# A change to a kernel

A Trainium2 kernel in raw Bass for eight cores. Each change is traced through the code before it is run; then its result is given, and at the end why.

## The inputs

From the reference program:

~~~python
D_MODEL = 1024
BATCH = 1
SEQ = 512
DEPTH = 1
HEAD_DIM = 64
ATTN_SCALE = HEAD_DIM ** -0.5
NSA_HEADS = 8
NSA_KV = 2
NSA_REP = NSA_HEADS // NSA_KV
NSA_WIDTH = NSA_HEADS * HEAD_DIM
CMP_LEN = 32
CMP_STRIDE = 16
CMP_HIDDEN = 256
SEL_LEN = 64
SEL_TOPN = 8
NSA_WINDOW = 512
SWA_HEADS = 8
SWA_KV = 2
SWA_REP = SWA_HEADS // SWA_KV
SWA_WIDTH = SWA_HEADS * HEAD_DIM
SWA_WINDOW = 128
Q_BLOCK = 128
D_FF = 2816
FFN_RES = 0.5
RMS_EPS = 1e-6
NEG_INF = -1e30
SEL_BONUS = 1e4
IN_SIZES = (NSA_WIDTH, 2 * NSA_KV * HEAD_DIM, 2 * NSA_KV * HEAD_DIM, 2 * NSA_KV * HEAD_DIM,
            3 * NSA_HEADS, SWA_WIDTH, 2 * SWA_KV * HEAD_DIM, 2 * D_MODEL)
IN_WIDTH = NSA_WIDTH + 6 * NSA_KV * HEAD_DIM + 3 * NSA_HEADS + SWA_WIDTH + 2 * SWA_KV * HEAD_DIM + 2 * D_MODEL
kernel_name = "hybrid_nsa_swa_sink_macaron_adaln"
_drawn_inputs = setup_inputs
def setup_inputs(seed: int = 0) -> dict:
    key = jax.random.key(seed)
    ks = jax.random.split(key, 25)
    L, D = DEPTH, D_MODEL
    def nrm(k, shape, scale):
        return jax.random.normal(k, shape, jnp.float32) * scale
    return {
        "x": nrm(ks[0], (BATCH, SEQ, D), 1.0),
        "c": nrm(ks[1], (BATCH, D), 1.0),
        "w_ada": nrm(ks[2], (L, D, 9 * D), D ** -0.5),
        "b_ada": nrm(ks[3], (L, 9 * D), 0.01),
        "g_ffn1": 1.0 + nrm(ks[4], (L, D), 0.02),
        "w1_gate": nrm(ks[5], (L, D, D_FF), D ** -0.5),
        "w1_up": nrm(ks[6], (L, D, D_FF), D ** -0.5),
        "w1_down": nrm(ks[7], (L, D_FF, D), D_FF ** -0.5),
        "g_mix": 1.0 + nrm(ks[8], (L, D), 0.02),
        "w_in": nrm(ks[9], (L, D, IN_WIDTH), D ** -0.5),
        "cmp_pos_k": nrm(ks[10], (L, CMP_LEN, HEAD_DIM), 0.1),
        "cmp_w1_k": nrm(ks[11], (L, CMP_LEN, HEAD_DIM, CMP_HIDDEN), (CMP_LEN * HEAD_DIM) ** -0.5),
        "cmp_w2_k": nrm(ks[12], (L, CMP_HIDDEN, HEAD_DIM), CMP_HIDDEN ** -0.5),
        "cmp_pos_v": nrm(ks[13], (L, CMP_LEN, HEAD_DIM), 0.1),
        "cmp_w1_v": nrm(ks[14], (L, CMP_LEN, HEAD_DIM, CMP_HIDDEN), (CMP_LEN * HEAD_DIM) ** -0.5),
        "cmp_w2_v": nrm(ks[15], (L, CMP_HIDDEN, HEAD_DIM), CMP_HIDDEN ** -0.5),
        "sinks": nrm(ks[16], (L, SWA_KV, SWA_REP), 1.0),
        "w_up_a": nrm(ks[17], (L, NSA_WIDTH, D), NSA_WIDTH ** -0.5),
        "w_up_b": nrm(ks[18], (L, SWA_WIDTH, D), SWA_WIDTH ** -0.5),
        "w_out": nrm(ks[19], (L, D, D), D ** -0.5),
        "g_ffn2": 1.0 + nrm(ks[20], (L, D), 0.02),
        "w2_gate": nrm(ks[21], (L, D, D_FF), D ** -0.5),
        "w2_up": nrm(ks[22], (L, D, D_FF), D ** -0.5),
        "w2_down": nrm(ks[23], (L, D_FF, D), D_FF ** -0.5),
        "g_final": 1.0 + nrm(ks[24], (D,), 0.02),
    }
def setup_inputs(seed=0):
    import zlib
    import numpy as np
    out = dict(_drawn_inputs(seed))
    spreads = {}
    factors = {'b_ada': 4.536,
     'g_ffn1': 6.8,
     'g_mix': 7.871,
     'cmp_pos_k': 8.0,
     'cmp_pos_v': 33.032,
     'g_ffn2': 7.691,
     'g_final': 8.091,
     'sinks': 8.0}
    for name, (base, spread) in spreads.items():
        noise = np.random.default_rng([zlib.crc32(name.encode()), seed]).standard_normal(out[name].shape)
        drawn = base * np.exp(spread * noise) if base else spread * noise
        out[name] = __import__('jax').numpy.asarray(drawn.astype(out[name].dtype))
    for name, factor in factors.items():
        out[name] = (out[name] * factor).astype(out[name].dtype)
    return out
~~~

## The kernel

This version passes the check below. Parts that the changes do not touch are left out, as marked.

~~~python
import math
from contextlib import ExitStack
import numpy as np
import concourse.bass as bass
from concourse import mybir
F32 = mybir.dt.float32
F32R = mybir.dt.float32r
I32 = mybir.dt.int32
ALU = mybir.AluOpType
ACT = mybir.ActivationFunctionType
AX = mybir.AxisListType
CORES = 8
P = 128
D = 1024
DT = D // P
T = 512
QT = T // P
OWN = T // CORES
OWN0 = T - OWN
FF = 2816
FT = FF // P
GROUPS = FT // 2
DH = 64
HEADS = 8
KV = 2
REP = HEADS // KV
PAIRS = HEADS // 2
CMP_LEN, CMP_STRIDE = 32, 16
NCB = T // CMP_STRIDE
HID_C = 256
# ... lines 31 to 37 left out
X_TILES = 2
HT = T // 2
V_G, V_SLOPE, V_SINK, V_FLAG = 72, 104, 108, 112
V_END = 113
B_ALL, B_SWA, B_CMP = 0, T, T + 2 * P
# ... lines 43 to 49 left out
FIRST = 4
FIRST_W = FIRST * 2 * P
SLICES = 5
# ... lines 53 to 56 left out
K_TILES = ["kc", "vc", "ks", "kw", "kb"]
KTS = len(K_TILES)
CH = 512
# ... lines 60 to 62 left out
SLOTS = 14
def block_names(name, words):
    return [f"{name}_{i}" for i in range(words // SLOT)]
CW1 = {c: block_names(f"cw1_{c}", CMP_LEN // 2 * HID_C) for c in "kv"}
Q = block_names("q", DT * 2 * CH)
GM = [block_names(f"gate_{c}", DT * D) for c in "ab"]
UP = [block_names(f"up_{c}", REP * D) for c in "ab"]
OUT = block_names("out", DT * D)
GU = [block_names(f"gu{c}", DT * 2 * chunk_width(c)) for c in range(CHUNKS)]
DN = [block_names(f"dn{c}", chunk_width(c) // P * D) for c in range(CHUNKS)]
STREAM = Q + GM[0] + [n for both in zip(CW1["k"], CW1["v"]) for n in both] + GM[1] + UP[0] + UP[1] + OUT + GU[0]
# ... lines 74 to 101 stand in the diff
    n = [0]
    def step(by=1):
        n[0] += by
        return n[0]
    return step
def split_terms(hi_a, lo_a, hi_b, lo_b):
    return ((hi_a, hi_b), (lo_a, hi_b), (hi_a, lo_b))
def allocate(nc, ctx):
# ... lines 110 to 112 left out
    def at(name, shape, dt, kb):
        return nc.alloc_sbuf_tensor_at(name, shape, dt, offset=base + int(kb * 1024))
# ... lines 115 to 119 left out
    k.at, k.sem = at, sem
    k.bank = [ctx.enter_context(nc.psum_tensor(f"bank{i}", [P, 512], F32)) for i in range(8)]
# ... lines 122 to 136 left out
    k.fac = at("factor", [P, 4, PAIRS], F32, 49.875)
# ... lines 138 to 140 left out
    k.idF = at("identF", [P, P], F32, 50.5)
    k.cw2 = at("cmp_w2", [P, 2, 2, DH], F32, 51)
# ... lines 143 to 153 left out
    k.hidh = at("f1_hid_hi", [P, 4, T], F32R, 106)
    k.hidl = at("f1_hid_lo", [P, 4, T], F32R, 114)
    k.sil = at("f1_sil", [P, 2, T], F32, 122)
    k.hid = at("f1_hid", [P, 2, T], F32, 126)
    k.ada = at("ada_ring", [P, ADA_RING, D], F32, 130)
    k.cbc = at("c_broadcast", [P, D], F32, 146)
# ... lines 160 to 170 stand in the diff
    k.sq1 = at("sq1", [P, 4, T], F32, 90)
    k.sum1 = at("sq1_sum", [P, T], F32, 98)
    k.y1 = [at(f"y1_{j}", [P, T], F32, kb) for j, kb in enumerate((106, 108, 110))]
# ... lines 174 to 180 stand in the diff
    k.blk = at("cmp_blocks", [P, 2, CMP_LEN // 2, KV, NCB], F32, 142)
    k.ge = at("gelu", [P, 4, HID_C], F32, 122)
# ... lines 183 to 196 stand in the diff
    k.mgT = at("merged_T", [P, QT, 2, OWN], F32, 13)
    k.sil2 = at("f2_sil", [OWN, 2, CH], F32, 122)
    k.hid2 = at("f2_hid", [OWN, 2, CH], F32, 126)
    k.hidT2 = at("f2_hid_T", [P, 2, CH // P, OWN], F32, 130)
    k.sq = at("own_squares", [P, DT, OWN], F32, 132)
    k.xn = at("own_xn", [P, DT, OWN], F32, 134)
    k.out = at("own_out", [P, DT, OWN], F32, 136)
    k.hg = at("own_h_gained", [P, DT, OWN], F32, 138)
    k.slot = [at(f"stream_slot{j}", [P, SLOT], F32, kb)
              for j, kb in enumerate(PLACE_KB)]
    return k
def norm_buffers(k, sq, total, y, ss, bc):
    s, at = Record(), k.at
    s.sq = at("sq2", [P, 4, HT], F32, sq)
    s.sum = at("sq_sum2", [P, HT], F32, total)
    s.y = [at(f"y2_{j}", [P, HT], F32, kb) for j, kb in enumerate(y)]
    s.s_sq, s.s_sum, s.s_sqmm, s.s_chain = (k.sem(f"n2_{x}") for x in ("sq", "sum", "sqmm", "chain"))
    s.s_rstd, s.s_bc, s.s_y = (k.sem(f"n2_{x}") for x in ("rstd", "bc", "y"))
    s.s_uh, s.s_ul = (k.sem(f"n2_{x}") for x in ("uh", "ul"))
    s.ss, s.bc = [k.bank[i] for i in ss], [k.bank[i] for i in bc]
    return s
OWN_HALF, PAST_HALF = 0, 1
def tokens_of(half):
    return slice(HT, T) if half == OWN_HALF else slice(0, HT)
def norm_scalar_square(k, s, act, t, half):
# ... lines 222 to 225 left out
    k.nc.scalar.activation(s.sq[:, t % 4], k.hT[:, t, tokens_of(half)], ACT.Square).then_inc(s.s_sq, 1)
# ... lines 227 to 246 left out
        mm = k.nc.tensor.matmul(s.bc[half][:, q * P:(q + 1) * P], k.rstd[:, column:column + 1].to_broadcast([P, P]),
                                k.idF[:, :], start=True, stop=True)
# ... lines 249 to 267 left out
def norm_power(k, pool, mean, rstd, ready, n, done):
    pool.wait_ge(ready, n)
    parts, cols = rstd.shape
    k.nc.gpsimd.tensor_tensor(rstd, mean, k.minus_half[0:parts, 0:cols], ALU.pow).then_inc(done, 1)
def split_hi(k, act, hi, raw, done):
    k.nc.scalar.activation(hi, raw, ACT.Copy).then_inc(done, 1)
def split_lo(builder, lo, raw, hi, done):
    builder.tensor_tensor(lo, raw, hi.bitcast(F32), ALU.subtract).then_inc(done, 1)
def build(nc, a):
    with ExitStack() as ctx:
        k = allocate(nc, ctx)
        S = k.sem
        bank = k.bank
        n2 = k.norm2
        s_vec, s_c, s_consts, s_idf, s_ones = S("vec_in"), S("c_in"), S("consts_in"), S("identity_in"), S("ones_set")
# ... lines 283 to 290 left out
        s_slice_in = [S(f"first_or_early_slot_in{j}") for j in range(SLICES)]
        s_slice_hi, s_slice_lo, s_step = S("first_hi"), S("first_lo"), S("first_step")
        bank_ss1, bank_bc1 = bank[7], bank[6]
        s_mod1, s_mod = S("mod1_ready"), S("mod_ready")
        pair = lambda name: [S(f"f1_{name}{s}") for s in range(2)]
        s_raw_gu, s_gu_hi, s_gu_lo = pair("gu_in"), pair("gu_hi"), pair("gu_lo")
        s_gate, s_up, s_sil = pair("gate"), pair("up"), pair("silu")
        s_hid, s_hid_hi, s_hid_lo = pair("hid"), pair("hid_hi"), pair("hid_lo")
# ... lines 299 to 306 stand in the diff
            return before + sum(signal_of(place) == first for place in PLACE[:i + 1])
        s_used = S("slot_used")
        s_k, s_k_out, s_v, s_v_out = S("k_projected"), S("k_copied"), S("v_projected"), S("v_copied")
        s_uo, s_ho = S("u_own"), S("h_own")
        s_blk = S("cmp_blocks")
        s_q_out, s_qT, s_qT_out = S("q_copied"), S("q_turned"), S("qT_copied")
        s_gn, s_gn_out = S("nsa_gates_projected"), S("nsa_gates")
        s_gx, s_th, s_ge, s_geT, s_geT_out = (S(x) for x in ("gelu_x", "gelu_tanh", "gelu", "gelu_turned",
                                                             "geluT_copied"))
        s_c2, s_c2_out = S("cmp_out"), S("cmp_copied")
        BR = ("kw", "ks", "kb", "kc")
        s_sc, s_add, s_max = S("scores"), S("scores_biased"), S("scores_maximum")
        s_exp, s_fac, s_p = S("exp"), S("factor"), S("weighted")
        upto = lambda b, p=PAIRS: PAIRS * BR.index(b) + p
# ... lines 321 to 339 left out
        def wait_product(eng, name):
            eng.wait_ge(s_used, item[name] + 1)
        def wait_weights(pe, name):
            i = item[name]
            pe.wait_ge(s_slot[PLACE[i]], 16 * loads_until(i))
        GLAST = GROUPS - 1
        EARLY_KEYS = 6
# ... lines 347 to 353 stand in the diff
        K_DONE = {"kb": 1, "kc": 2, "vc": 3, "ks": 4, "kw": 5}
        ada_of_group = [[], [], list(range(ADA_GATE, ADA_GATE + ADA_PER_GROUP))]
# ... lines 356 to 361 stand in the diff
        def gu_parts(g, s):
            return [x[:, s] for x in k.gu]
        def dn_parts(g):
# ... lines 365 to 376 left out
        def copy_pT(copy, b, p):
            g, pr = p // 2, p % 2
            n, rows = key_tiles(b), NCB if b == "kc" else P
            src = bank[5 + turned[b, p] % 2][0:rows, 0:n * P].rearrange("k (t c) -> k t c", t=n)
            cols = slice(pr * P, (pr + 1) * P)
# ... lines 382 to 389 left out
        with nc.Block() as block:
            @block.sync
            def _(sp):
# ... lines 393 to 405 left out
                def load_dn(g):
                    if g == GLAST:
                        sp.wait_ge(s_up[0], GROUPS)
                        sp.wait_ge(s_dn_hi, 2 * g)
                    elif g == 0:
                        sp.wait_ge(s_ss1, 1)
                    elif g == 1:
                        sp.wait_ge(s_up[1], 2)
                    elif g == 2:
                        sp.wait_ge(s_dn_mm, DT)
                    else:
                        sp.wait_ge(s_dn_mm, DT * g)
# ... lines 418 to 420 left out
                def load_stream(i):
                    j = PLACE[i]
                    if FREED_BY[i]:
                        sp.wait_ge(s_used, FREED_BY[i])
                    elif j == ADA_A:
                        sp.wait_ge(s_ada_used, len(ADA_ORDER))
                    elif j == 0:
                        sp.wait_ge(s_up[0], GROUPS)
                    elif j == U_A:
                        if i < P_FIRST:
                            sp.wait_ge(s_up[1], GROUPS)
                        else:
                            sp.wait_ge(s_y, 1)
                    elif j == P_A:
                        sp.wait_ge(s_pT, turned["kw", PAIRS - 1])
                    elif j == P_B:
                        sp.wait_ge(s_pT, turned["ks", PAIRS - 1])
                    elif j == 2:
# ... lines 439 to 448 stand in the diff
                    tiles = slice(part * X_TILES, (part + 1) * X_TILES)
                    sp.dma_start(k.hT[:, tiles], a.xT[part]).then_inc(s_x[part], 16)
                for kt in range(DT):
                    load_ada(2 * kt)
                    load_ada(2 * kt + 1)
                    if kt == 0:
                        sp.dma_start(k.vec[:, :], a.vec).then_inc(s_vec, 16)
# ... lines 456 to 462 left out
                for g in range(2, GROUPS):
# ... lines 464 to 471 left out
                    if g == 2:
                        for dst, src in ((k.cw2[:, :, :, :], a.cw2), (k.cpos[:, :, :], a.cpos),
                                         (k.wgn[:, :, :], a.wgn), (k.tab[:, :], a.tab)):
                            sp.dma_start(dst, src).then_inc(s_consts, 16)
                    if g < GLAST:
                        load_gu(g + 1, 1)
# ... lines 478 to 484 stand in the diff
                        load_stream(0)
                    load_dn(g)
                for i in range(1, len(STREAM)):
                    load_stream(i)
                sp.wait_ge(s_h3, 3)
                sp.dma_start(a.out.rearrange("(t p) n -> p t n", p=P), k.out[:, :, :]).then_inc(s_store, 16)
                sp.wait_ge(s_store, 16)
            @block.gpsimd
            def _(pool):
                G = nc.gpsimd
                G.memset(k.ones_row[:, :], 1.0).then_inc(s_ones, 1)
                G.memset(k.ones[:, :], 1.0).then_inc(s_ones, 1)
                G.memset(k.minus_half[:, :], -0.5).then_inc(s_ones, 1)
                pool.wait_ge(s_ones, 3)
                norm_power(k, pool, k.mean[:, :], k.rstd[:, :], s_chain1, 1, s_rstd1)
                def power2(half):
                    cols = slice(half * HT // P, (half + 1) * HT // P)
                    norm_power(k, pool, k.mean[:, cols], k.rstd[:, cols], n2.s_chain, half + 1, n2.s_rstd)
                power2(OWN_HALF)
# ... lines 504 to 522 stand in the diff
                norm_power(k, pool, k.mean[0:OWN, 0:1], k.rstd[0:OWN, 0:1], n3.s_chain, 1, n3.s_rstd)
                pool.wait_ge(s_h3, 2)
                G.tensor_tensor(k.hg[:, :, :], k.ho[:, :, :], wide(k.vec[:, V_G + 3 * DT:V_G + 4 * DT]), ALU.mult)\
                    .then_inc(n4.s_u, 1)
                norm_power(k, pool, k.mean[0:OWN, 0:1], k.rstd[0:OWN, 0:1], n4.s_chain, 1, n4.s_rstd)
            @block.scalar
            def _(act):
                A = nc.scalar
                act.dma_start(k.idF[:, :], a.ident).then_inc(s_idf, 16)
# ... lines 532 to 540 left out
                def slice_hi(kt):
                    act.wait_ge(s_slice_in[kt % SLICES], (kt // SLICES + 1) * 16)
                    split_hi(k, act, k.first[1][:, kt % SLICES], k.first[0][:, kt % SLICES], s_slice_hi)
                def gu_hi(g, s):
                    act.wait_ge(s_raw_gu[s], (g - 1) * 16)
                    raw, hi, _ = gu_parts(g, s)
                    split_hi(k, act, hi, raw, s_gu_hi[s])
                def dn_hi(g):
                    raw, hi, _ = dn_parts(g)
                    if g == GLAST:
                        act.wait_ge(s_up[1], GROUPS)
# ... lines 552 to 589 left out
                for g in range(3, GROUPS):
# ... lines 591 to 594 left out
                    if g < GLAST:
                        gu_hi(g + 1, 0)
                    hid_hi(g, 1)
# ... lines 598 to 607 stand in the diff
                    norm_scalar_square(k, n2, act, t, half)
                for t in range(DT):
                    square2(OWN_HALF, t)
                for t in range(DT):
                    norm_high(k, n2, act, t, OWN_HALF)
# ... lines 613 to 616 left out
                act.wait_ge(s_dn_mm, DT * GROUPS + DT)
# ... lines 618 to 622 left out
                def keys_out(name):
                    act.wait_ge(s_k, K_DONE[name])
                    width = T if name != "kb" else HT
                    A.activation(k.kT[name][:, :], bank[K_BANK[K_TILES.index(name)]][:, 0:width], ACT.Copy).then_inc(s_k_out, 1)
                def values_out(tt):
                    act.wait_ge(s_v, V_ORDER.index(tt) + 1)
                    n = 2 if tt < 2 else 3
                    A.activation(k.v[:, tt, 0:n].rearrange("p b c -> p (b c)"), bank[V_BANK[tt]][:, 0:n * P],
                                 ACT.Copy).then_inc(s_v_out, 1)
                def merge_gate_out(x):
                    wait_product(act, GM[x][-1])
                    A.activation(k.gm[x][:, :], bank[GM_BANK[x]][:, :], ACT.Sigmoid).then_inc(s_gm_out, 1)
# ... lines 635 to 638 left out
                act.wait_ge(s_qT, 1)
                A.activation(k.qT[:, :, :, :].rearrange("p s m i -> p m s i"),
                             bank[3][:, :].rearrange("p (m s i) -> p m s i", m=REP, s=2), ACT.Copy).then_inc(s_qT_out, 1)
                keys_out("kw")
# ... lines 643 to 648 stand in the diff
                def exps(b, places=range(PAIRS)):
                    for n in places:
                        p = pair_order(b)[n]
                        act.wait_ge(s_max, upto(b, n + 1))
                        if b == "kb" and n == 0:
                            act.wait_ge(s_nmin, 1)
                        x = BR.index(b)
                        A.activation(k.s[b][:, p], k.s[b][:, p], ACT.Exp, bias=k.nmax[:, x, p:p + 1],
                                     accum_out=k.den[:, x, p:p + 1]).then_inc(s_exp, 1)
                    if b == "kb":
                        act.wait_ge(s_den, 1)
                        A.activation(k.sink_exp[:, :], k.sink_exp[:, :], ACT.Exp).then_inc(s_sexp, 1)
                def pT_out(b, pairs=range(PAIRS)):
                    for p in pairs:
                        act.wait_ge(s_pT, turned[b, p])
                        copy_pT(A.copy, b, p).then_inc(s_pT_out, 1)
# ... lines 665 to 685 stand in the diff
                for x in range(2):
                    act.wait_ge(s_y, x + 1)
                    A.activation(k.y[:, x].rearrange("p m i -> p (m i)"), bank[x][:, 0:2 * P], ACT.Copy)\
# ... lines 689 to 693 left out
                def rows_out(name, done):
                    wait_product(act, name)
                    for cols in row_halves:
                        A.activation(k.rows[:, cols], bank[6][:, cols], ACT.Copy).then_inc(done, 1)
                rows_out(OUT[-1], s_o_out)
                def own_squares(o, h_done):
                    for h in range(2):
                        act.wait_ge(h_done, h + 1)
                        tiles = slice(h * QT, (h + 1) * QT)
                        A.activation(k.sq[:, tiles], k.ho[:, tiles], ACT.Square).then_inc(o.s_sq, 1)
                own_squares(n3, s_h2)
                A.activation(k.warm[:, :], k.ones[:, :], ACT.Silu)
                for c in range(CHUNKS):
# ... lines 707 to 710 left out
                    A.activation(k.sil2[:, c % 2, 0:w], bank[2 + c % 2][0:OWN, 0:w], ACT.Silu).then_inc(s_sil2, 1)
# ... lines 712 to 718 left out
            def _(dve):
# ... lines 720 to 744 left out
                def slice_lo(kt):
                    dve.wait_ge(s_slice_hi, kt + 1)
                    raw, hi, lo = (x[:, kt % SLICES] for x in k.first)
                    split_lo(V, lo, raw, hi, s_slice_lo)
                def gu_lo(g, s):
                    dve.wait_ge(s_gu_hi[s], g - 1)
                    raw, hi, lo = gu_parts(g, s)
                    split_lo(V, lo, raw, hi, s_gu_lo[s])
                def dn_lo(g):
                    raw, hi, lo = dn_parts(g)
# ... lines 755 to 829 left out
                for g in range(3, GROUPS):
# ... lines 831 to 845 left out
                        add_down(g - 1, m)
                    if g < GLAST:
                        gu_lo(g + 1, 1)
# ... lines 849 to 855 stand in the diff
                        dve.wait_ge(s_mod, 3)
                        for x in (1, 2):
                            V.scalar_tensor_tensor(k.gain[:, x], k.mod[:, (3 * x + 1) * DT:(3 * x + 2) * DT], 1.0,
                                                   k.vec[:, V_G + x * DT:V_G + (x + 1) * DT], ALU.add, ALU.mult)
                        V.tensor_copy(k.gate[:, 1], k.mod[:, 5 * DT:6 * DT])
                        V.tensor_scalar(k.gate[:, 2], k.mod[:, 8 * DT:], 0.5, None, ALU.mult).then_inc(s_mod, 1)
                def add_last(half, m):
                    u, cols = half * DT + m, tokens_of(half)
                    dve.wait_ge(s_dn_mm, GLAST * DT + u + 1)
                    V.scalar_tensor_tensor(k.hT[:, m, cols], bank[LAST_BANKS[u % len(LAST_BANKS)]][:, 0:HT],
                                           k.gate[:, 0, m:m + 1], k.hT[:, m, cols], ALU.mult, ALU.add).then_inc(s_bank, 1)
                def mean2(half):
                    dve.wait_ge(n2.s_sqmm, half + 1)
# ... lines 869 to 881 left out
                dve.wait_ge(n2.s_bc, 1)
# ... lines 883 to 907 left out
                for c in range(2):
                    dve.wait_ge(s_k, K_DONE[K_TILES[c]])
                    for g in range(KV):
                        for par in range(2):
                            half = slice(par * DH, (par + 1) * DH)
                            dst, pos = k.blk[half, c, :, g], k.cpos[half, c]
                            rows = bank[c][g * DH:(g + 1) * DH, :]
# ... lines 915 to 943 left out
                def biased(b, places=range(PAIRS)):
                    i = BR.index(b)
                    lo, w = {"kw": (B_ALL, T), "ks": (B_ALL, T), "kb": (B_SWA, 2 * P), "kc": (B_CMP, NCB)}[b]
# ... lines 947 to 1039 left out
            def _(pe):
                M = nc.tensor.matmul
                def gate_up(g, s, kts, parts=(0, 1)):
                    _, hi, lo = gu_parts(g, s)
# ... lines 1044 to 1051 left out
                def down(g):
                    _, hi, lo = dn_parts(g)
# ... lines 1054 to 1068 left out
                def down_last(half, m):
                    _, hi, lo = k.dn_last
                    u, cols, w = half * DT + m, tokens_of(half), slice(m * P, (m + 1) * P)
# ... lines 1072 to 1118 left out
                def first_product(kt, f, part, j):
                    _, hi, lo = (x[:, kt % SLICES] for x in k.first)
# ... lines 1121 to 1123 left out
                tiles = [(f, part) for f in range(FIRST) for part in range(2)]
# ... lines 1125 to 1159 left out
                for m in range(DT):
                    if m == 2:
                        norm_tensor_sums(k, n2, pe, 0)
                    if m == 6:
# ... lines 1164 to 1186 stand in the diff
                    rows = slice(tt % 2 * P, (tt % 2 + 1) * P)
                    for kt in range(DT):
                        for j, (x, v) in enumerate(split_terms(k.u2h[half][:, kt, rows], k.u2l[half][:, kt, rows],
                                                               k.vhi[:, kt, 0:w], k.vlo[:, kt, 0:w])):
                            mm = M(bank[V_BANK[tt]][:, 0:w], x, v, start=(kt == 0 and j == 0),
                                   stop=(kt == DT - 1 and j == 2))
                    mm.then_inc(s_v, 1)
                def both_halves(out, x, w, n, first, last):
                    for h in range(2):
                        mm = M(out[h * OWN:(h + 1) * OWN, 0:n], x, w[:, h * n:(h + 1) * n], start=first, stop=last,
                               skip_group_check=True)
                    return mm
                def project(out, names, xs, n=CH, hook=None, hook_block=None):
                    per = SLOT // (2 * n)
                    for b, name in enumerate(names):
                        if hook and b == (hook_block or len(names) // 2):
                            hook()
                        wait_weights(pe, name)
                        here = xs[b * per:(b + 1) * per]
                        for j, x in enumerate(here):
                            i = b * per + j
                            mm = both_halves(out, x, weights(name)[:, j * 2 * n:(j + 1) * 2 * n], n, i == 0,
                                             i == len(xs) - 1)
                        mm.then_inc(s_used, 1)
                u_own = [k.uo[:, kt] for kt in range(DT)]
# ... lines 1212 to 1225 stand in the diff
                pe.wait_ge(s_q_out, 1)
# ... lines 1227 to 1239 stand in the diff
                mm.then_inc(s_gn, 1)
                def compress():
                    per = SLOT // HID_C
                    pe.wait_ge(s_k_out, 2)
# ... lines 1244 to 1252 left out
                def scores(b):
                    if b == "kw":
                        pe.wait_ge(s_qT_out, 1)
                        pe.wait_ge(s_v_out, 2)
                        pe.wait_ge(s_blk, 2)
                    elif b == "ks":
                        pe.wait_ge(s_add, upto("kw"))
                    elif b == "kb":
                        pe.wait_ge(s_add, upto("ks"))
                    else:
                        pe.wait_ge(s_c2_out, 1)
                    for pr in range(2):
                        for g in range(KV):
                            rows = slice(g * DH, (g + 1) * DH)
                            q = k.qT[rows, 1 if b == "kb" else 0, pr * 2:pr * 2 + 2].rearrange("p r i -> p (r i)")
                            keys_ = (k.kcT if b == "kc" else k.kT[b])[rows, :]
                            mm = M(scores_bank(b, g * 2 + pr), q, keys_, start=(pr == 0 or b in ("kw", "ks")), stop=True,
                                   skip_group_check=True)
                        if b in ("kw", "ks") or pr == 1:
                            mm.then_inc(s_sc, 2 if b in ("kw", "ks") else PAIRS)
                def turn(b):
                    n, rows = key_tiles(b), NCB if b == "kc" else P
                    for p in range(PAIRS):
                        i = turned[b, p]
                        pe.wait_ge(s_p, upto(b, p + 1))
                        if i == 2:
                            pe.wait_ge(s_gx, 1)
# ... lines 1280 to 1287 stand in the diff
                    n = key_tiles(b)
                    for t in range(n):
                        for g in range(KV):
                            cols = slice(g * DH, (g + 1) * DH)
                            if b == "kc":
                                v, p = k.vc[:, g], k.pT[b][:, g]
                            else:
                                v = k.v[:, t + QT - n, {"ks": 0, "kw": 1, "kb": 2}[b], cols]
                                p = k.pT[b][:, g, t]
                            mm = M(out[cols, 0:2 * P], v, p, start=(first and t == 0), stop=(last and t == n - 1),
                                   skip_group_check=True)
                    return mm
# ... lines 1300 to 1333 stand in the diff
                pe.wait_ge(s_add, upto("kc"))
                for x in range(2):
                    pe.wait_ge(s_y_out, x + 1)
                    project(bank[2 + x], UP[x], [k.y[:, x, m] for m in range(REP)])
# ... lines 1338 to 1345 left out
                project(bank[6], OUT, [k.mgT[:, t % QT, t // QT] for t in range(DT)],
                        hook=lambda: pe.wait_ge(s_mgT_out, 2), hook_block=1)
# ... lines 1348 to 1417 left out
def kernel(**inputs):
# ... lines 1419 to 1421 left out
    cols = lambda v: v.reshape(-1, P).T
    w_in = x["w_in"][0]
    at = {"qn": 0, "kc": 512, "vc": 640, "ks": 768, "vs": 896, "kw": 1024, "vw": 1152, "gn": 1280, "qs": 1304,
          "kb": 1816, "vb": 1944, "ga": 2072, "gb": 2072 + D}
    tiles = lambda w: w.reshape(-1, P, w.shape[-1])
# ... lines 1427 to 1450 left out
    shared = dict(
# ... lines 1452 to 1456 left out
        wk=np.stack([tiles(part(n, P)).transpose(1, 0, 2) for n in K_TILES], axis=1),
        wv=tiles(np.concatenate([part(n, P) for n in ("vs", "vw", "vb")], axis=1)).transpose(1, 0, 2),
        wgn=tiles(part("gn", 3 * HEADS)[:, gate_order]).transpose(1, 0, 2),
        cw2=np.stack([x[n][0].reshape(2, P, DH).transpose(1, 0, 2) for n in ("cmp_w2_k", "cmp_w2_v")], axis=1),
# ... lines 1461 to 1467 left out
    for core in range(CORES):
        table, flag = _tables(core)
        rolled = np.roll(x["x"][0], -OWN * (core + 1), axis=0)
        cores.append(dict(shared, xT=np.ascontiguousarray(rolled.T.reshape(DT // X_TILES, X_TILES, P, T).transpose(0, 2, 1, 3)),
                          tab=table, vec=np.ascontiguousarray(np.concatenate(vec + [flag, unused], axis=1))))
# ... lines 1473 to 1483 left out
~~~

## The check

Each version is built for the chip and then run in the instruction-level simulator with its race detector on. The run must end, and the outputs must be finite and agree with the reference within bounds. A version can fail by a data race, a semaphore race, a deadlock, NaN or inf, wrong values, a read of memory that it has not written, or a refusal by the build. The simulator fills memory that was never written with NaN and refuses most reads of bytes that still belong to an earlier tile. The race detector takes semaphore waits and drains, with what follows from them, as order. Queue order serves between TensorE's matmuls and transposes, except in the row-tile case below; on another engine it does not order a compute instruction's write after an earlier compute instruction's read, whatever the distance. It also counts as data races, when nothing orders them, two engines on one PSUM bank and 32-partition quadrant, reads included; two matmuls from different row tiles of one tiling mode into one bank and quadrant; and two Pool instructions in which different Q7 cores both read or both write the same 16 partitions, the cores being counted from each operand's start partition. A wait on an engine's compute instruction covers its earlier compute instructions. Most reads of SBUF or PSUM bytes last written under another tensor's name are refused, padding included.

## Change 1, to the kernel above

~~~diff
--- before.py
+++ after.py
@@ -74,28 +74,31 @@
 for _c in range(1, CHUNKS):
     STREAM += GU[_c] + DN[_c - 1]
 STREAM += DN[-1]
-PLACE_KB = (74, 82, 90, 98, 58, 66, 106, 114, 150, 182, 158, 190, 166, 174, 130, 138, 32, 40, 16, 24)
+PLACE_KB = (74, 82, 90, 98, 58, 66, 106, 114, 150, 158, 186, 166, 194, 174, 130, 138, 32, 40, 16, 24, 122)
 PLACES = len(PLACE_KB)
-ADA_A, ADA_B, U_A, U_B, P_A, P_B = 14, 15, 16, 17, 18, 19
-PLACE = [ADA_A, 0, U_A, U_B, ADA_B, 1, 2, 3, 4, 5]
-FREED_BY = [0] * 10
-for _place in (ADA_A, 0, 1, 2, 3):
-    FREED_BY.append(PLACE.index(_place) + 1)
-    PLACE.append(_place)
-PLACE += [8, 9, 10, 11]
-FREED_BY += [0] * 4
-for _slot in (8, 9, 11):
-    FREED_BY.append(_slot + 1)
-    PLACE.append(PLACE[_slot])
-PLACE += [12, 13, 6, 7]
-FREED_BY += [0] * 4
+ADA_A, ADA_B, U_A, U_B, P_A, P_B, F_X = 14, 15, 16, 17, 18, 19, 20
+K_SLIDING, K_A, K_B, K_C, K_D, V_A = 8, 9, 10, 11, 12, 13
+PLACE = [ADA_A, 0, U_A, U_B, ADA_B, 1, 2, 3, F_X, 4, 5]
+FREED_BY = [0] * len(PLACE)
+def reuse(*slots):
+    for slot in slots:
+        FREED_BY.append(slot + 1)
+        PLACE.append(PLACE[slot])
+def fresh(*places):
+    for place in places:
+        FREED_BY.append(0)
+        PLACE.append(place)
+reuse(0, 1)
+fresh(K_SLIDING)
+reuse(5, 6, 7)
+fresh(K_A, K_B, K_C, K_D, V_A, 6, 7)
+reuse(9, 10)
 P_FIRST = len(PLACE)
-PLACE += [P_A, PLACE[12], PLACE[13], P_B, PLACE[14], PLACE[15], U_A, U_B]
-FREED_BY += [0, 13, 14, 0, 15, 16, 0, 0]
-while len(PLACE) < len(STREAM):
-    _slot = len(PLACE) - SLOTS - 4
-    FREED_BY.append(_slot + 1)
-    PLACE.append(PLACE[_slot])
+fresh(P_A)
+reuse(12, 13, 14, 15)
+fresh(P_B, U_A, U_B)
+for _slot in range(16, 16 + len(STREAM) - len(PLACE)):
+    reuse(_slot)
 class Record:
     pass
 def counter():
@@ -160,11 +163,12 @@
     k.ada_extra = [at(f"ada_extra{j}", [P, D], F32, kb) for j, kb in enumerate((190, 194, 198, 202))]
     k.c_row = at("c_row", [1, D], F32, 112)
     k.ones_row = at("ones_row", [1, P], F32, 116)
-    k.kraw = at("k_w_raw", [P, KTS, DT, P], F32, 150)
-    k.klo = at("k_w_lo", [P, KTS, DT, P], F32R, 150)
-    k.khi = at("k_w_hi", [P, KTS, DT, P], F32R, 182)
-    k.vraw = at("v_w_raw", [P, DT, 3 * P], F32, 170)
-    k.vlo = at("v_w_lo", [P, DT, 3 * P], F32R, 170)
+    four = [P, KTS - 1, DT, P]
+    k.kraw, k.klo, k.khi = (at("k_w_raw", four, F32, 158), at("k_w_lo", four, F32R, 158), at("k_w_hi", four, F32R, 186))
+    one = [P, DT, P]
+    k.kbraw, k.kblo, k.kbhi = (at("kb_w_raw", one, F32, 150), at("kb_w_lo", one, F32R, 150), at("kb_w_hi", one, F32R, 154))
+    k.vraw = at("v_w_raw", [P, DT, 3 * P], F32, 174)
+    k.vlo = at("v_w_lo", [P, DT, 3 * P], F32R, 174)
     k.vhi = at("v_w_hi", [P, DT, 3 * P], F32R, 106)
     k.uo = at("u_own", [P, DT, OWN], F32, 202)
     k.ho = at("h_own", [P, DT, OWN], F32, 204)
@@ -174,7 +178,7 @@
     k.rms1 = at("rms1_broadcast", [P, T], F32, 100)
     k.u2h = [at(f"u2_hi_{name}", [P, DT, HT], F32R, kb) for name, kb in (("own", 16), ("past", 32))]
     k.u2l = [at(f"u2_lo_{name}", [P, DT, HT], F32R, kb) for name, kb in (("own", 24), ("past", 40))]
-    k.norm2 = norm_buffers(k, sq=146, total=122, y=(124, 125, 126), ss=(2, 7), bc=(3, 2))
+    k.norm2 = norm_buffers(k, sq=146, total=118, y=(119, 120, 121), ss=(2, 7), bc=(3, 2))
     k.kT = {"ks": at("kT_selected", [P, T], F32, 0), "kw": at("kT_window", [P, T], F32, 2),
             "kb": at("kT_sliding", [P, 2 * P], F32, 4)}
     k.v = at("values", [P, QT, 3, P], F32, 5)
@@ -183,14 +187,13 @@
     k.geT = at("gelu_T", [P, 2, P], F32, 126)
     k.kcT = at("kc_T", [P, NCB], F32, 127)
     k.vc = at("vc", [NCB, KV, DH], F32, 127.25)
-    k.qT = at("q_T", [P, 2, REP, OWN], F32, 128)
+    k.qT = at("q_T", [P, 2, REP, OWN], F32, 13)
     k.s = {"kw": at("p_window", [P, PAIRS, T], F32, 16), "ks": at("p_selected", [P, PAIRS, T], F32, 24),
            "kb": at("p_sliding", [P, PAIRS, 2 * P], F32, 130), "kc": at("p_cmp", [P, PAIRS, NCB], F32, 138)}
     k.pT = {"kw": at("pT_window", [P, KV, QT, 2 * P], F32, 32), "ks": at("pT_selected", [P, KV, QT, 2 * P], F32, 40),
             "kb": at("pT_sliding", [P, KV, 2, 2 * P], F32, 134), "kc": at("pT_cmp", [NCB, KV, 2 * P], F32, 138.5)}
-    k.q = at("q_rows", [P, CH], F32, 119)
-    k.diag = {b: at(f"diagonal_{b}", [P, PAIRS, P], F32, kb) for b, kb in (("kw", 142), ("ks", 146), ("kb", 148), ("kc", 122))}
-    k.y = at("y_T", [P, 2, REP, OWN], F32, 200)
+    k.q = at("q_rows", [P, CH], F32, 13)
+    k.y = at("y_T", [P, 2, REP, OWN], F32, 184)
     k.gm = [at(f"merge_gates_{n}", [P, HALF], F32, kb) for n, kb in (("a", 11), ("b", 144))]
     k.mg = at("merge_parts", [P, 2, HALF], F32, 146)
     k.rows = at("rows_before_transpose", [P, HALF], F32, 11)
@@ -299,8 +302,8 @@
         s_raw_dn, s_raw_dn1 = pair("dn_in"), pair("dn_early_in")
         s_dn_hi, s_dn_lo, s_dn_mm, s_bank = S("f1_dn_hi"), S("f1_dn_lo"), S("f1_down"), S("f1_down_bank_free")
         s_kv_in, s_k_hi, s_k_lo, s_v_hi, s_v_lo = S("kv_w_in"), S("k_w_hi"), S("k_w_lo"), S("v_w_hi"), S("v_w_lo")
-        s_slot = [S(f"slot_in{j}") for j in range(SLOTS)] + s_slice_in + s_slice_in[1:2]
-        signal_of = lambda place: ADA_B if place == P_B else place
+        s_slot = [S(f"slot_in{j}") for j in range(SLOTS)] + s_slice_in + s_slice_in[1:2] + s_slice_in[4:5]
+        signal_of = lambda place: {P_B: ADA_B, F_X: P_A}.get(place, place)
         def loads_until(i):
             first = signal_of(PLACE[i])
             before = len(range(first - SLOTS, DT, SLICES)) if first >= SLOTS else 0
@@ -347,7 +350,7 @@
         row_halves = [slice(h * HALF // 2, (h + 1) * HALF // 2) for h in range(2)]
         LAST_BANKS = (4, 5, 6, 7, 0, 1)
         V_BANK = (6, 4, 7, 2)
-        GM_BANK = (7, 7)
+        GM_BANK = (7, 4)
         V_ORDER = (2, 3, 0, 1)
         K_BANK = (0, 1, 4, 5, 6)
         KB = K_TILES.index("kb")
@@ -356,6 +359,8 @@
         ada_of_group += [list(range(i, i + ADA_PER_GROUP))
                          for i in range(ADA_GATE + ADA_PER_GROUP, len(ADA_ORDER), ADA_PER_GROUP)]
         ada_of_group += [[] for _ in range(GROUPS - len(ada_of_group))]
+        def k_parts(i):
+            return tuple(x[:, :, :] for x in (k.kbraw, k.kbhi, k.kblo)) if i == KB else (k.kraw[:, i], k.khi[:, i], k.klo[:, i])
         def ada_weights(i):
             j = i % ADA_BUFS
             return k.ada[:, j] if j < ADA_RING else k.ada_extra[j - ADA_RING][:, :]
@@ -439,10 +444,17 @@
                         sp.wait_ge(s_dn_mm, DT * GLAST)
                     elif j == 4:
                         sp.wait_ge(s_dn_mm, DT * GROUPS + DT)
-                    elif j == 8:
+                    elif j == K_SLIDING:
+                        sp.wait_ge(s_k, K_DONE["kb"])
+                    elif j == K_A:
+                        sp.wait_ge(s_k, K_DONE["vc"])
+                    elif j == K_C:
                         sp.wait_ge(s_k, KTS)
-                    elif j == 12:
+                    elif j == V_A:
                         sp.wait_ge(s_v, QT)
+                    elif j == F_X:
+                        for s in range(2):
+                            sp.wait_ge(s_hid_lo[s], GROUPS)
                     sp.dma_start(k.slot[j][:, :], a.stream[i]).then_inc(s_slot[j], 16)
                 sp.dma_start(k.c_row[:, :], a.c).then_inc(s_c, 16)
                 for part in range(DT // X_TILES):
@@ -478,7 +490,8 @@
                     if g == 3:
                         sp.dma_start(k.kraw[:, 0:2], a.wk[:, 0:2]).then_inc(s_kv_in, 16)
                     elif g == 4:
-                        sp.dma_start(k.kraw[:, 2:], a.wk[:, 2:]).then_inc(s_kv_in, 16)
+                        sp.dma_start(k.kraw[:, 2:], a.wk[:, 2:KB]).then_inc(s_kv_in, 16)
+                        sp.dma_start(k.kbraw[:, :, :], a.wk[:, KB]).then_inc(s_kv_in, 16)
                     elif g == 5:
                         sp.dma_start(k.vraw[:, :, :], a.wv).then_inc(s_kv_in, 16)
                     if g == GLAST:
@@ -504,19 +517,20 @@
                 pool.wait_ge(s_bank, DT * GROUPS)
                 G.tensor_copy(k.ho[:, :, :], k.hT[:, :, OWN0:T]).then_inc(s_ho, 1)
                 power2(PAST_HALF)
-                def diagonals(b):
+                def weigh(b):
                     i = BR.index(b)
                     pool.wait_ge(s_fac, i + 1)
-                    for p in range(0, PAIRS, 2):
-                        G.tensor_tensor(k.diag[b][:, p:p + 2], k.idF[:, :].unsqueeze(1).to_broadcast([P, 2, P]),
-                                        k.fac[:, i, p:p + 2].unsqueeze(2).to_broadcast([P, 2, P]), ALU.mult).then_inc(s_p, 2)
-                pool.wait_ge(s_idf, 16)
-                wait_product(pool, CW1["v"][-1])
-                diagonals("kw")
-                diagonals("ks")
-                diagonals("kb")
-                pool.wait_ge(s_geT, 1)
-                diagonals("kc")
+                    width = {"kw": T, "ks": T, "kb": 2 * P, "kc": NCB}[b]
+                    if b == "kc":
+                        G.tensor_tensor(k.s[b][:, :, :], k.s[b][:, :, :],
+                                        k.fac[:, i].unsqueeze(2).to_broadcast([P, PAIRS, width]), ALU.mult)\
+                            .then_inc(s_p, PAIRS)
+                        return
+                    for p in range(PAIRS):
+                        G.tensor_tensor(k.s[b][:, p], k.s[b][:, p], k.fac[:, i, p:p + 1].to_broadcast([P, width]),
+                                        ALU.mult).then_inc(s_p, 1)
+                for b in BR:
+                    weigh(b)
                 wide = lambda x: x.unsqueeze(2).to_broadcast([P, DT, OWN])
                 pool.wait_ge(s_h2, 2)
                 G.tensor_tensor(k.hg[:, :, :], k.ho[:, :, :], wide(k.gain[:, 2]), ALU.mult).then_inc(n3.s_u, 1)
@@ -598,10 +612,11 @@
                     if g < GLAST:
                         gu_hi(g + 1, 1)
                     if g == GLAST - 1:
-                        act.wait_ge(s_kv_in, 48)
+                        act.wait_ge(s_kv_in, 64)
                         act.wait_ge(s_ada_used, len(ADA_ORDER))
                         for i in range(KTS):
-                            split_hi(k, act, k.khi[:, i], k.kraw[:, i], s_k_hi)
+                            raw, hi, _ = k_parts(i)
+                            split_hi(k, act, hi, raw, s_k_hi)
                 dn_hi(GLAST)
                 def square2(half, t):
                     act.wait_ge(s_bank, DT * (GLAST + half) + t + 1)
@@ -643,6 +658,8 @@
                 keys_out("ks")
                 values_out(2)
                 values_out(3)
+                values_out(0)
+                values_out(1)
                 act.wait_ge(s_gn, 1)
                 A.activation(k.gn[:, :, :], bank[6][:, 0:3 * PAIRS].rearrange("p (b x) -> p b x", b=3),
                              ACT.Sigmoid).then_inc(s_gn_out, 1)
@@ -665,21 +682,20 @@
                 exps("kw")
                 act.wait_ge(s_gx, 4)
                 A.activation(k.ge[:, 2], k.ge[:, 1], ACT.Tanh, scale=math.sqrt(2 / math.pi)).then_inc(s_th, 1)
-                exps("ks", (0, 1))
+                pT_out("kw", (0, 1))
+                exps("ks", (0,))
+                pT_out("kw", (2, 3))
                 act.wait_ge(s_geT, 1)
                 A.activation(k.geT[:, :, :].rearrange("p h n -> p (h n)"), bank[7][:, 0:2 * P], ACT.Copy)\
                     .then_inc(s_geT_out, 1)
-                values_out(0)
-                exps("ks", (2, 3))
-                values_out(1)
+                exps("ks", (1, 2, 3))
                 act.wait_ge(s_c2, 1)
                 A.activation(k.kcT[:, :], bank[7][:, 2 * P:2 * P + NCB], ACT.Copy)
                 A.activation(k.vc[:, :, :].rearrange("n g d -> n (g d)"), bank[7][0:NCB, 3 * P:4 * P], ACT.Copy)\
                     .then_inc(s_c2_out, 1)
-                pT_out("kw")
                 exps("kb")
+                exps("kc")
                 pT_out("ks")
-                exps("kc")
                 pT_out("kb")
                 pT_out("kc")
                 merge_gate_out(1)
@@ -849,7 +865,8 @@
                     if g == GLAST - 1:
                         for i in range(KTS):
                             dve.wait_ge(s_k_hi, i + 1)
-                            split_lo(V, k.klo[:, i], k.kraw[:, i], k.khi[:, i], s_k_lo)
+                            raw, hi, lo = k_parts(i)
+                            split_lo(V, lo, raw, hi, s_k_lo)
                         dve.wait_ge(s_ada_used, len(ADA_ORDER))
                         V.tensor_tensor(k.mod[:, 3 * DT:], k.mod_raw[:, 3 * DT:], k.vec[:, 3 * DT:9 * DT], ALU.add)\
                             .then_inc(s_mod, 1)
@@ -1164,23 +1181,28 @@
                         norm_tensor_broadcast(k, n2, pe, 0)
                     down_last(1, m)
                 def keys(i, kt, half, terms):
-                    products = split_terms(k.khi[:, i, kt], k.klo[:, i, kt], k.u2h[half][:, kt], k.u2l[half][:, kt])
+                    _, hi, lo = k_parts(i)
+                    products = split_terms(hi[:, kt], lo[:, kt], k.u2h[half][:, kt], k.u2l[half][:, kt])
                     cols = slice(0, HT) if i == KB else tokens_of(half)
                     for j in terms:
                         w, x = products[j]
                         mm = M(bank[K_BANK[i]][:, cols], w, x, start=(kt == 0 and j == 0), stop=(kt == DT - 1 and j == 2))
                     if kt == DT - 1 and j == 2 and half == (OWN_HALF if i == KB else PAST_HALF):
                         mm.then_inc(s_k, 1)
-                def keys_of(half, kt):
-                    tiles = [i for i in range(KTS) if half == OWN_HALF or i != KB]
-                    pe.wait_ge(n2.s_uh, half * DT + kt + 1)
-                    for i in tiles:
-                        if half == OWN_HALF and kt == 0 and i == KB:
+                def own_keys(kt):
+                    pe.wait_ge(n2.s_uh, OWN_HALF * DT + kt + 1)
+                    for i in range(KTS):
+                        if kt == 0 and i == KB:
                             pe.wait_ge(s_bank, DT * GROUPS + DT - 1)
-                        keys(i, kt, half, (0, 1))
-                    pe.wait_ge(n2.s_ul, half * DT + kt + 1)
-                    for i in tiles:
-                        keys(i, kt, half, (2,))
+                        keys(i, kt, OWN_HALF, (0, 1))
+                    pe.wait_ge(n2.s_ul, OWN_HALF * DT + kt + 1)
+                    for i in range(KTS):
+                        keys(i, kt, OWN_HALF, (2,))
+                def past_keys(i):
+                    for kt in range(DT):
+                        pe.wait_ge(n2.s_uh, PAST_HALF * DT + kt + 1)
+                        pe.wait_ge(n2.s_ul, PAST_HALF * DT + kt + 1)
+                        keys(i, kt, PAST_HALF, (0, 1, 2))
                 def token_values(tt):
                     w = 2 * P if tt < 2 else 3 * P
                     half = OWN_HALF if tt >= 2 else PAST_HALF
@@ -1212,14 +1234,14 @@
                 pe.wait_ge(s_k_lo, KTS)
                 pe.wait_ge(s_bank, DT * GROUPS + DT - 2)
                 for kt in range(EARLY_KEYS):
-                    keys_of(OWN_HALF, kt)
+                    own_keys(kt)
                 def past_sums():
                     pe.wait_ge(s_bank, DT * GROUPS + DT)
                     norm_tensor_sums(k, n2, pe, PAST_HALF)
                 pe.wait_ge(s_uo, DT)
                 project(bank[3], Q, u_own, hook=past_sums)
                 for kt in range(EARLY_KEYS, DT):
-                    keys_of(OWN_HALF, kt)
+                    own_keys(kt)
                     if kt == DT - 2:
                         norm_tensor_broadcast(k, n2, pe, PAST_HALF)
                 project(bank[GM_BANK[0]], GM[0], u_own)
@@ -1227,13 +1249,17 @@
                 for m in range(REP):
                     mm = nc.tensor.transpose(bank[3][:, m * P:(m + 1) * P], k.q[:, m * P:(m + 1) * P], k.idF[:, :])
                 mm.then_inc(s_qT, 1)
-                for kt in range(DT):
-                    keys_of(PAST_HALF, kt)
+                for i in range(KTS):
+                    if i != KB:
+                        past_keys(i)
                 pe.wait_ge(s_v_lo, 1)
                 pe.wait_ge(s_gm_out, 1)
                 token_values(2)
                 token_values(3)
-                pe.wait_ge(s_k_out, 1)
+                pe.wait_ge(s_k_out, 3)
+                token_values(0)
+                token_values(1)
+                pe.wait_ge(s_v_out, 3)
                 pe.wait_ge(s_consts, 64)
                 for kt in range(DT):
                     mm = both_halves(bank[6], k.uo[:, kt], k.wgn[:, kt], 3 * PAIRS, kt == 0, kt == DT - 1)
@@ -1280,8 +1306,8 @@
                         if i >= 3:
                             pe.wait_ge(s_pT_out, i - 2)
                         for t in range(n):
-                            mm = M(bank[5 + i % 2][0:rows, t * P:(t + 1) * P], k.s[b][:, p, t * rows:(t + 1) * rows],
-                                   k.diag[b][:, p], start=True, stop=True)
+                            mm = nc.tensor.transpose(bank[5 + i % 2][0:rows, t * P:(t + 1) * P],
+                                                     k.s[b][:, p, t * rows:(t + 1) * rows], k.idF[:, :])
                         mm.then_inc(s_pT, 1)
                 def values(b, out, first, last):
                     pe.wait_ge(s_pT_out, turned[b, PAIRS - 1])
@@ -1300,34 +1326,32 @@
                 scores("kw")
                 compress()
                 scores("ks")
-                pe.wait_ge(s_gn_out, 1)
-                token_values(0)
+                turn("kw")
                 pe.wait_ge(s_ge, 2)
                 for h in range(2):
                     mm = nc.tensor.transpose(bank[7][:, h * P:(h + 1) * P], k.ge[:, 0, h * P:(h + 1) * P], k.idF[:, :])
                 mm.then_inc(s_geT, 1)
-                pe.wait_ge(s_k_out, 3)
-                token_values(1)
-                pe.wait_ge(s_geT_out, 1)
-                for g in range(KV):
-                    for h in range(2):
-                        M(bank[7][g * DH:(g + 1) * DH, 2 * P:2 * P + NCB], k.cw2[:, 0, h],
-                          k.geT[:, h, g * NCB:(g + 1) * NCB], start=(h == 0), stop=(h == 1), skip_group_check=True)
-                for g in range(KV):
-                    for h in range(2):
-                        cols = slice(DH + g * NCB, DH + (g + 1) * NCB)
-                        mm = M(bank[7][0:NCB, 3 * P + g * DH:3 * P + (g + 1) * DH], k.geT[:, h, cols], k.cw2[:, 1, h],
-                               start=(h == 0), stop=(h == 1), skip_group_check=True)
-                mm.then_inc(s_c2, 1)
-                scores("kb")
-                scores("kc")
+                def between_merge_gates():
+                    pe.wait_ge(s_geT_out, 1)
+                    for g in range(KV):
+                        for h in range(2):
+                            M(bank[7][g * DH:(g + 1) * DH, 2 * P:2 * P + NCB], k.cw2[:, 0, h],
+                              k.geT[:, h, g * NCB:(g + 1) * NCB], start=(h == 0), stop=(h == 1), skip_group_check=True)
+                    for g in range(KV):
+                        for h in range(2):
+                            cols = slice(DH + g * NCB, DH + (g + 1) * NCB)
+                            mm = M(bank[7][0:NCB, 3 * P + g * DH:3 * P + (g + 1) * DH], k.geT[:, h, cols], k.cw2[:, 1, h],
+                                   start=(h == 0), stop=(h == 1), skip_group_check=True)
+                    mm.then_inc(s_c2, 1)
+                    scores("kb")
+                    scores("kc")
                 pe.wait_ge(s_v_out, QT)
-                turn("kw")
-                project(bank[GM_BANK[1]], GM[1], u_own, hook=lambda: turn("ks"))
+                project(bank[GM_BANK[1]], GM[1], u_own, hook=between_merge_gates)
+                pe.wait_ge(s_add, upto("kb"))
+                values("kw", bank[0], True, False)
+                turn("ks")
                 turn("kb")
                 turn("kc")
-                pe.wait_ge(s_add, upto("kb"))
-                values("kw", bank[0], True, False)
                 values("ks", bank[0], False, False)
                 values("kc", bank[0], False, True).then_inc(s_y, 1)
                 values("kb", bank[1], True, True).then_inc(s_y, 1)
~~~

### Trace

1. Hunks in the diff's order.
 - Placement: `PLACE_KB` gains place 20 (`F_X`, 122 KB). Places 9 to 13 move, and `PLACE`/`FREED_BY` are rebuilt.
 - SBUF: K weights split into four tiles (158/186) plus `kb` (150/154), V raw to 174, norm2 sum and y to 118 to 122, `qT` and `q` to 13, `y` to 184, diagonals gone.
 - `s_slot[20]`, `signal_of`, `GM_BANK` (7,4), `k_parts`, new load waits, and a fourth `s_kv_in` DMA.
 - Pool: `weigh` in place. ACT: `values_out`, `pT_out` and `exps` reordered. DVE: `k_parts`.
 - PE: `own_keys`/`past_keys`, values 0 and 1 earlier, `turn` by transpose, hook `between_merge_gates`.

2. Place table by hand. Blocks are Q 0-3, GM0 4-7, cw1 8-11, GM1 12-15, UP 16-19, OUT 20-23, GU0 from 24.
 - Items 0-10 get places 14,0,16,17,15,1,2,3,20,4,5. Items 11,12 get 14,0 (freed at 1,2). Item 13 gets 8.
 - Items 14-16 get 1,2,3 (freed 6,7,8). Items 17-23 get 9,10,11,12,13,6,7. Items 24,25 get 4,5 (freed 10,11).
 - P_FIRST=26: item 26 gets 18, 27-30 get 0,8,1,2 (freed 13-16), 31-33 get 19,16,17.
 - Item 34 reuses slot 16. `range(16, 16+len(STREAM)-34)` gives the exact remaining length, and its 18-slot period covers 18 distinct places, without 14, 15 and 20. Each `FREED_BY` equals slot+1, which is the `s_used` count in PE order.

3. Does `F_X` (122-130) hit live data? `sil` and `hid` lie at 122-130. The load waits `s_hid_lo[s]` ≥ 11 for both s; the low split reads `hid`, which was made from `sil`. The norm2 total, `qT` and `diag["kc"]` have left the range. `ge` at 122, `geT` and `kcT` come after the compression product, so after item 8 is used. Clear.

4. Does the shared semaphore of `F_X` race? `signal_of` maps it to 18, that is `s_slice_in[4]`, with `range(4,8,5)` = 1 earlier load. Item 8 therefore waits 32 and item 26 waits 48. Item 26 is issued after `s_pT` ≥ the last `kw` turn, and PE passed compression, hence the wait on 32, before that turn. Never two in flight.

5. Norm2 at 118-122 over `hidl` (114-122): the last group is 10, so with two-group buffering it uses 114-118 and group 9 uses 118-122. `square2(OWN_HALF, t)` waits `s_bank` ≥ 80+t+1, so `down(9)` has been consumed. `vhi` ends at 106+12=118. Place 7 loads after V_A's `s_v` ≥ 4, behind every use of norm2 y. That closes it, except that the index of `hidl` is in left-out lines.

6. K and V bytes. `kraw` is 4·4 KB, 158-174; `vraw` is 12 KB, 174-186; `khi` is 186-202; `uo` starts at 202.
 - Place 9 (158-166) is kc and vc low, and waits `s_k` ≥ 3. Place 10 (186-194) is their high parts, behind it on SP. Place 11 waits `s_k` ≥ 5, and place 12 follows. Place 8 (150-158) waits `s_k` ≥ 1.
 - `past_keys` runs kc, vc, ks, kw, which gives 2,3,4,5 as in `K_DONE`; kb gives 1 from the own half.
 - `y` at 184-186 is above place 13's end, 182. Loads are 1+2+1 DMAs, so ACT's 64 is the full total. What earlier owned 182-186 at g=5 is not printed.

7. `q` at 13-15 may overlay `hT`, whose address is left out. `gm[0]` at 11 and `v` at 5 already imply reuse of that area. `qT` is written after `s_qT`, so after PE read `q`; `mgT` at 13 comes far later. The place of the copy into `q` relative to the past half's norm reads is not printed. ACT's `q` code appears to stand after the norm lines, but this cannot be settled here.

8. PSUM for values. `token_values(0)` (bank 6) and `(1)` (bank 4) wait `s_k_out` ≥ 3, so kb, kw and ks are copied out. The gates then write bank 6 after `s_v_out` ≥ 3, which is tt 2,3,0. ACT's order 2,3,0,1 matches `V_ORDER`. No PE wait depends on a later PE product.

9. `pe.wait_ge(s_gn_out, 1)` is removed, and `turn("kw")` writes bank 6 at i=1. Is the sigmoid's read ordered? The turn waits `s_p` ≥ 1, Pool waits `s_fac`, and the factor rests on `exps("kw")`, behind the sigmoid on ACT. A wait on a compute instruction covers the earlier compute instructions of that engine. At i=2 (bank 5) the explicit `s_gx` ≥ 1 guards the compression read, provided the first GELU increment is that read; it is left out.

10. Deadlock. PE runs scores kw, compress, scores ks, turn kw. ACT runs exps kw, tanh, `pT_out` 0,1, exps ks 0, `pT_out` 2,3, then `s_geT`. Turn i=3 needs `s_pT_out` 1 and i=4 needs 2, both reachable. `s_geT` follows turn kw. DVE must give the kw factor before it blocks on kb scores; its lines are left out, and no printed line shows the contrary order. GM1's hook then runs c2, scores kb and kc. ACT's exps kb and kc need only those, and turn ks follows. SP item 26 needs turn kw, and PE needs no item ≥ 26 before it.

11. GM1 in bank 4 interrupted by the hook: c2 is in bank 7. `s_add` kb guards bank 0, and `s_add` kc guards banks 2 and 3, so kc scores appear to be there. Bank 4's old reader is covered by `s_v_out` ≥ 4. ACT's `merge_gate_out(1)` precedes `s_y_out`, which PE awaits before its later products.

12. `weigh`: Pool reads and writes only SBUF, all operands starting at partition 0. Increments are 1 per pair and 4 for kc, total 16, matching `upto`. Each s tile was written by exp before `s_fac`. The transposes of [128,128] and [128,32] with `idF` in fp32 give [128,128] and [32,128], the same product as weighting through the diagonal. The in-place rewrite harms no printed reader. pT kw at 32-40 is written after values 0 and 1 read `u2` past.

13. Place 14 item 11 (130-138) against `s["kb"]`: scores kb come after compression. `blk` at 142-150 is written after GM0 used item 4 at 138-146. Both hold.

14. No printed line yields a fault. The riskiest new access is the early `turn("kw")` in banks 6 and 5, closed by the `s_p` chain and `s_gx`. The doubt left is DVE's unseen order and the address of `q`. The forecast is a pass.

Verdict before the run: it passes the check (chance of passing: 74 in 100).

### Result

The version passed the check. It also gave the right result on a Trainium2 chip.

## Why change 1 passed

A near version failed with a data race:

~~~text
RaceCondition: Single-core race (core 0)
WRITE(y_T_145) without proper synchronization with prior op WRITE(stream_slot12_170) that updates slot_in12 to 16, but this WRITE only waited on slot_in12 >= 0. The prior op is SDMA packets on HWDGE queue of SP (qSPDynamicHW) engines 0,1,2,3,4,5,6,7,8,9,10,11,12,13,14,15 (#154 on engine 0).
Prior Instruction I-446 :  SP DMACopy out=[dt.float32@stream_slot12_170_set:[[2048, 128], [1, 2048]]] in=[dt.float32@in_stream_set+5242880:[[2048, 128], [1, 2048]]] queue=qSPDynamicHW mode=Copy oob_is_err=True cce_op=AluOpType.bypass single_packet=False ant_dge_precooked=True  update:S[slot_in12]+=16
[cut]
~~~

From that version to this one:

~~~diff
--- before.py
+++ after.py
@@ -194,5 +194,5 @@
             "kb": at("pT_sliding", [P, KV, 2, 2 * P], F32, 134), "kc": at("pT_cmp", [NCB, KV, 2 * P], F32, 138.5)}
     k.q = at("q_rows", [P, CH], F32, 13)
-    k.y = at("y_T", [P, 2, REP, OWN], F32, 200)
+    k.y = at("y_T", [P, 2, REP, OWN], F32, 184)
     k.gm = [at(f"merge_gates_{n}", [P, HALF], F32, kb) for n, kb in (("a", 11), ("b", 144))]
     k.mg = at("merge_parts", [P, 2, HALF], F32, 146)
~~~

The easiest place to break was `k.y`. It is `[P, 2, REP, OWN]` in fp32, 512 words or 2 KB, and ACT writes it before PE's first `OUT` product.

The new `PLACE_KB` puts place 10 at 186-194, place 12 at 194-202 and place 13 at 174-182. `at("y_T", ..., 184)` puts `y` at 184-186, the upper half of the 4 KB gap at 182-186 between places 13 and 10. The last older users of those bytes, `vraw` and `vlo` at 174-186, are finished: PE issues `token_values` before the product that raises `s_y`.

The near version kept `y` at 200, so 200-202 was the last 2 KB of place 12. The source offset in its message, 5242880, divided by 128 × 2048 is 20. Item 20 is the first `OUT` block, and `fresh(K_A, K_B, K_C, K_D, ...)` gives it `K_D` = 12. Its load waits only for key and earlier conditions, and PE waits for its data only at the `OUT` product. ACT waits for `s_y` and never for slot 12, as "only waited on slot_in12 >= 0" says.

By the code, either order can be wrong: `y` lands on `OUT` weights that are still needed, or the weights land on `y` before PE has read it (values not run). Before this change 200 lay in no slot, because place 11 ended at 198. The rule is the checker's, as in the message: a compute engine's write and an SP DMA's write to the same bytes need a semaphore order.

The trace in hindsight. The forecast was right. Step 6 decided it: it put `y` at 184-186, above place 13's end at 182, and listed place 10 from 186. It did not set `y` against that upper edge or against its old address, and step 14 named the early `turn("kw")` as riskiest instead.

One false step. Step 1: "Places 9 to 13 move"; only 9 to 12 move, place 13 stays at 174.

Steps 5, 7, 9, 10 and 11 rested partly on left-out lines; "so kc scores appear to be there" in step 11 is a guess. The pass settles, for the checker, the doubts about the address of `q`, DVE's order and the first `s_gx` increment. The chip run gave the right result.

To carry over. When a change moves streaming slots to new addresses, lay every fixed buffer that is live while a slot is loaded or still unused against the new ranges at both edges, including buffers whose own line did not change.
